# A change to a kernel

A Trainium2 kernel in raw Bass. Each change is traced through the code before it is run; then its result is given, and at the end why.

## The inputs

From the reference program:

~~~python
D_MODEL = 1024
BATCH = 1
SEQ = 256
DEPTH = 1
N_HEADS_A = 8
HEAD_DIM = 64
WIDTH_A = N_HEADS_A * HEAD_DIM
IDX_HEADS = 8
IDX_DIM = 64
TOPK_MAX = 256
N_HEADS_B = 8
WIDTH_B = N_HEADS_B * HEAD_DIM
N_BUCKETS = 32
MAX_DISTANCE = 128
PEER_HEADS = 8
N_KEYS = 128
N_EXPERTS = N_KEYS * N_KEYS
PEER_QDIM = 256
PEER_HALF = PEER_QDIM // 2
PEER_TOPK = 16
Q_BLOCK = 128
TOK_CHUNK = 128
EPS = 1e-6
IN_SPLIT_SIZES = (WIDTH_A, WIDTH_A, WIDTH_A,
                  IDX_HEADS * IDX_DIM, IDX_DIM, IDX_HEADS,
                  WIDTH_B, WIDTH_B, WIDTH_B,
                  D_MODEL, D_MODEL)
IN_WIDTH = 3 * WIDTH_A + IDX_HEADS * IDX_DIM + IDX_DIM + IDX_HEADS + 3 * WIDTH_B + 2 * D_MODEL
MEM_LEN = 256
CONV_CH = D_MODEL // 4
MOBA_WIDTH = D_MODEL // 2
N_MOBA_HEADS = MOBA_WIDTH // HEAD_DIM
GLA_WIDTH = D_MODEL // 4
N_GLA_HEADS = 4
GLA_DV = GLA_WIDTH // N_GLA_HEADS
GLA_DK = GLA_DV // 2
GLA_KEY_WIDTH = N_GLA_HEADS * GLA_DK
GLA_GATE_RANK = 16
GLA_CHUNK = 64
def setup_inputs(seed=0):
    out = dict(first_inputs(seed))
    for name, value in second_inputs(seed + 1).items():
        if name != "x":
            out[name + "_2"] = value
    return out
def setup_inputs(seed=0):
    import zlib
    import numpy as np
    out = dict(_drawn_inputs(seed))
    spreads = {}
    factors = {'b_ada': 3.869,
     'norm1_g': 3.13,
     'norm2_g': 2.907,
     'sc_conv_b_2': 6.102,
     'gla_b_gate_2': 8.0,
     'gla_norm_g_2': 4.015,
     'norm_xattn_g_2': 8.0,
     'norm_mem_g_2': 7.302,
     'ffn_conv_b_2': 23.552,
     'norm_ffn_g_2': 8.0}
    for name, (base, spread) in spreads.items():
        noise = np.random.default_rng([zlib.crc32(name.encode()), seed]).standard_normal(out[name].shape)
        drawn = base * np.exp(spread * noise) if base else spread * noise
        out[name] = __import__('jax').numpy.asarray(drawn.astype(out[name].dtype))
    for name, factor in factors.items():
        out[name] = (out[name] * factor).astype(out[name].dtype)
    return out
~~~

## The kernel

This version passes the check below. Parts that the changes do not touch are left out, as marked.

~~~python
import math
from contextlib import ExitStack
import numpy as np
import concourse.bass as bass
from concourse import mybir
from concourse.alu_op_type import AluOpType as ALU
ACT = mybir.ActivationFunctionType
F32 = mybir.dt.float32
U32 = mybir.dt.uint32
F32R = mybir.dt.float32r
F16 = mybir.dt.float16
AX = mybir.AxisListType.X
T = 256
NC = 2048
UNIT = 1024
NEG = -1.0e30
LOW = -3.0e38
GONE = -3.4e38
EPS = 1e-6
# ... lines 20 to 25 stand in the diff
        self.e = e
        self.met = {}
    def wait_ge(self, sem, v):
        if self.met.get(id(sem), 0) < v:
            self.e.wait_ge(sem, v)
            self.met[id(sem)] = v
class Tally:
    def __init__(self, sem):
        self.sem = sem
# ... lines 35 to 39 left out
class Jobs:
# ... lines 41 to 44 left out
    def step(self, n=3):
# ... lines 46 to 51 left out
def flat(ap):
    return ap.rearrange("p a b -> p (a b)")
def tri3(ap, n):
    return ap.rearrange("p (a b) -> p a b", a=n)
class Plan:
    def __init__(self):
        self.units = []
        self.part = {}
        self.at = {}
    def add(self, name, n, where, kind="split"):
        for _ in range(n):
            j = self.part.get(name, 0)
            self.part[name] = j + 1
            self.at[name, j] = len(self.units)
            self.units.append((name, j, where, kind))
    def slots(self, sets):
        n = len(self.units)
        turn, last, uses = {}, {}, {}
        self.slot, self.use, self.slot_prev = [0] * n, [0] * n, [None] * n
        for i, (_, _, where, _) in enumerate(self.units):
# ... lines 72 to 76 left out
    def buffers(self, ring_of, lead_of, late, free):
        n = len(self.units)
        self.buf, self.buf_prev = [None] * n, [None] * n
        self.hi_no, self.raw_no = [0] * n, [0] * n
        last, at, hi, raw = {}, {}, 0, 0
        order, newest, before = {}, None, ()
        for i, (_, _, _, kind) in enumerate(self.units):
            if kind == "raw":
                raw += 1
                self.raw_no[i] = raw
                continue
            hi += 1
            self.hi_no[i] = hi
            ring = ring_of(i)
            if ring not in order:
                known = sorted((x for x in ring if x in before and x != newest), key=last.get)
                new = [x for x in ring if x not in before]
                order[ring] = ([x for x in new if x in free] + known + [x for x in ring if x == newest]
                               + [x for x in new if x not in free])
                before = ring
            k = at.get(ring, 0)
            at[ring] = k + 1
            b = newest = order[ring][k % len(ring)]
            self.buf[i], self.buf_prev[i] = b, last.get(b)
            last[b] = i
        self.hi_at, self.lo_at = [[] for _ in range(n)], [[] for _ in range(n)]
        m = 0
        for i in range(n):
            while m < n and m <= i + lead_of(i) and (self.buf_prev[m] is None or self.buf_prev[m] < i):
                if self.units[m][3] != "raw":
                    self.hi_at[i].append(m)
                    self.lo_at[late.get(m, min(i + 1, m) if m > i else i)].append(m)
                m += 1
            assert m > i, i
    def lows(self, on_pool):
        self.lo_pool = [k != "raw" and on_pool(i) for i, (_, _, _, k) in enumerate(self.units)]
        self.lo_no = [0] * len(self.units)
        v = g = 0
        for i, (_, _, _, k) in enumerate(self.units):
# ... lines 116 to 123 left out
    def products(self, stages):
# ... lines 125 to 130 left out
        for s in stages:
# ... lines 132 to 157 left out
            else:
                _, name = s
                n += 1
                self.block_no[name, taken[name]] = n
# ... lines 162 to 169 stand in the diff
            P.add(nm, 1, "far")
            P.add("w_ada", 1, "far", "raw")
    P.add("w_pa", 4, "far")
# ... lines 173 to 177 left out
    P.add("w2_mq", 1, "four")
    for nm, k in [("w2_mq", 3), ("w2_mk", 4), ("w2_lr", 1), ("w2_mv", 4), ("w2_gk", 2), ("w2_gv", 2),
                  ("w2_cc", 2), ("w2_ch", 2), ("w2_cb", 2), ("w2_go", 2), ("w2_o", 8), ("w2_xl", 1), ("w2_xq", 2), ("w2_xv", 2), ("w2_xo", 2), ("w_up", 43), ("w_dn", 22)]:
# ... lines 181 to 202 stand in the diff
    P.products(
        [("lin", "w_qi", 4, 8), ("one", "w_ki"), ("lin", "w_qb", 4, 8), ("lin", "w_kb", 4, 8), ("nat", "w_vb", 512),
         ("lin", "w_qa", 4, 8), ("lin", "w_ka", 4, 8), ("nat", "w_va", 512), ("lin", "w_g", 16, 8), ("lin", "w_pb", 8, 4),
# ... lines 206 to 211 left out
EVAC = [("w_qi", 2, "A", 1), ("w_ki", 1, "A", 3), ("w_qb", 2, "A", 1), ("w_kb", 2, "A", 1), ("w_vb", 2, "A", 1),
        ("w_qa", 2, "A", 1), ("w_ka", 2, "A", 1), ("w_va", 2, "A", 1), ("w_g", 8, "A", 1), ("w_pb", 4, "V", 1), ("w_pa", 4, "V", 1),
        ("w_o", 4, "V", 2), ("w_pq", 8, "A", 1), ("u", 64, "A", 1), ("w2_xk", 1, "A", 1), ("fn", 4, "V", 2),
# ... lines 215 to 221 stand in the diff
        ring = RINGS.get(name, (0, 1))
        for p in range(blocks):
# ... lines 224 to 239 left out
def square_row(q, k):
    return ROW[k % 4] if q in (0, 3) or k == 0 else (3, 4, 0)[(k - 1) % 3]
def adds_before(q):
    return sum(ADDS[:q])
def sums_before(q):
    return sum(SUMS[:q])
# ... lines 246 to 266 left out
def build(nc, A, out, scratch, x_kept):
    with ExitStack() as ctx:
        V, S, G, TE, SP = nc.vector, nc.scalar, nc.gpsimd, nc.tensor, nc.sync
        P = stream_plan()
        U = P.units
        EV = evac_counts()
        bank_of, att_bank = block_banks(), attention_banks()
        def sb(name, shape, dt=F32, where=ctx):
            return where.enter_context(nc.sbuf_tensor(name, shape, dt))
        def sem(name):
            return ctx.enter_context(nc.semaphore(name))
        ringb = sb("ringb", [128, 4, UNIT])
        split = sb("split", [128, 3, 2, UNIT], F32R)
        xT = sb("xT", [128, 8, T])
        mod = sb("mod", [128, 48])
        H_all = sb("H", [128, 16 + 16 * T], F32R)
        H = H_all[:, 0:16 * T].rearrange("p (z k t) -> p z k t", z=2, k=8)
        cst = sb("cst", [128, 768])
        vecs = sb("vecs", [128, A["vecs"].shape[1]])
        sm = sb("sm", [128, 160])
        sb("gap6", [128, 16])
        rT = sb("rT", [128, 5, T])
        banks = []
        for i in (0, 1, 2, 3, 4, 6, 7):
            bank = ctx.enter_context(nc.psum_tensor(f"bank{i}", [128, 1024 if i == 4 else 512], F32))
            banks += [bank[:, 0:512], bank[:, 512:1024]] if i == 4 else [bank]
            if i == 4:
                cond_ps = bank[:, :]
        with ExitStack() as ph:
            far = sb("far", [128, 3, UNIT], where=ph)
            PA = sb("PA", [128, 20624], where=ph)
            Yb = sb("Yb", [128, 2, 4, T], F32R, where=ph)
            Ya = sb("Ya", [128, 2, 4, T], F32R, where=ph)
            sb("gap0", [128, 16], where=ph)
            zbuf = sb("zbuf", [128, 2, 3, 384], where=ph)
# ... lines 302 to 307 stand in the diff
        with ExitStack() as ph:
            sb("gap5", [128, 3 * UNIT + 16], where=ph)
            U1_all = sb("U1", [128, 2, 8, T + 64], F32R, where=ph)
        far2 = sb("far2", [128, 6, UNIT])
        with ExitStack() as ph:
            sb("gap1", [128, 16], where=ph)
            Ym = sb("Ym", [128, 2, 8, T], F32R, where=ph)
            MH = sb("MH", [128, 2, 8, T], F32R, where=ph)
# ... lines 316 to 325 left out
        def pieces(t, *sizes):
            at, got = 0, []
# ... lines 328 to 332 left out
        ident, ones, tri_gt = cst[:, 0:128], cst[:, 128:256], cst[:, 256:384]
        up_strict, bd64, iota = cst[:, 384:512], cst[:, 512:640], cst[:, 640:768]
        up2 = up_strict.rearrange("p (o i) -> p o i", o=1).broadcast_to((128, 2, 128))
        qiT, kiT, qaT, kaT, va, qbT, kbT, vb, sg, bm, madd, relw, sc_a = pieces(
# ... lines 337 to 339 left out
        relb, wk = relw[:, 0:2048], relw[:, 2048:2304]
        xs3 = tri3(relb, 8)
# ... lines 342 to 347 stand in the diff
        def diagonals(z):
            return tri3(z, 3)[:, 0:3:2, :]
# ... lines 350 to 362 left out
        skt = PR[:, 80 * 256:80 * 256 + 2048]
        cpn = rT[:, 4, :]
# ... lines 365 to 371 stand in the diff
        t_col = [rt[:, i, :].bitcast(F16).rearrange("p (a i b) -> p a i b", a=2, b=2) for i in range(2)]
        iota2 = rt[:, 2, 0:128].bitcast(F16).rearrange("p (i b) -> p i b", b=2)
# ... lines 374 to 380 left out
        fn, s2 = sc_b[:, 0:2048], sc_b[:, 2048:2304]
        gf2 = tri3(sc_g[:, 0:1024], 8)
        uv = tri3(uT, 2)
        xqT = ctmp
# ... lines 385 to 391 stand in the diff
            return (bufs2 if n >= XL0 else bufs1)[P.buf[n]]
        VO = A["voff"]
        def vec(name, j, n=1):
            o = VO[name] + j
            return vecs[:, o:o + n]
        slot_in = [sem(f"slot_in{i}") for i in range(13)]
        vecs_in, cst_in, x_in, oh_in, rb_in, sk_in, mem_in, bmm_in, wg_in, bg_in, gc_in = (
# ... lines 399 to 404 stand in the diff
            sem(n) for n in ("sq_done", "sq_add", "sq_sum", "rt_done", "nw_done", "r_done", "n_t", "n_hi", "n_lo", "n_keep"))
        sq_pair = sem("sq_pair")
# ... lines 407 to 410 left out
        b_rep, b_mm, b_cp = sem("b_rep"), sem("b_mm"), sem("b_cp")
# ... lines 412 to 424 left out
        g_p, g_a, g_v, g_g = sem("g_p"), sem("g_a"), sem("g_v"), sem("g_g")
        cv_z, cv_c, cv_hi, cv_lo = sem("cv_z"), sem("cv_c"), sem("cv_hi"), sem("cv_lo")
# ... lines 427 to 433 stand in the diff
            return (ev_a if eng == "A" else ev_v, n)
        eps = sm[:, 124:125]
# ... lines 436 to 438 left out
        def recip(q):
            return banks[2][:, T:2 * T] if q == 3 else rT[:, 0, :] if q == 4 else banks[7][:, T:2 * T]
# ... lines 441 to 444 left out
        first_pq = [banks[bank_of["w_pq", c]] for c in (0, 2)]
        shift1 = mod[:, 24:32].rearrange("p (k o) -> p k o", o=1).broadcast_to((128, 8, 2))
# ... lines 447 to 453 stand in the diff
        def bias_m(h, t, W):
            a = 0 if t == 0 else 128
# ... lines 456 to 466 left out
        def tensor_program(t):
            jobs = Jobs()
            freed = [None] * 8
            st = {"pos": 0}
            def mm(o, l, r, start, stop):
                return TE.matmul(o, l, r, start=start, stop=stop, skip_group_check=True)
            def mm3(o, l, r, start, stop):
                mm(o, l[0], r[0], start, False)
                mm(o, l[0], r[1], False, False)
                return mm(o, l[1], r[0], False, stop)
            def claim(b):
                if freed[b]:
                    t.wait_ge(*freed[b])
                return banks[b]
            def unit(name, conc=3):
                while U[st["pos"]][0] == "w_ada":
                    st["pos"] += 1
                n = st["pos"]
                assert U[n][0] == name, (U[n], name)
                st["pos"] += 1
                jobs.step(conc)
                if P.lo_pool[n]:
                    t.wait_ge(lo_g, P.lo_no[n])
                else:
                    t.wait_ge(lo_v, P.lo_no[n])
                return buf(n)
# ... lines 493 to 556 left out
            def one(name, rhs, need, p=0):
                wh, wl = unit(name)
                b = bank_of[name, p]
                claim(b)
                for k in range(8):
                    need(k)
                    last = mm3(banks[b][:, 0:T], (wh[:, k * 128:(k + 1) * 128], wl[:, k * 128:(k + 1) * 128]), rhs(k), k == 0, k == 7)
                last.then_inc(pe_done, 1)
                freed[b] = evac(name, p)
# ... lines 566 to 572 left out
            def sum_up(q, src, first, last):
                mm(banks[7][:, 0:T], ones, src, first, last).then_inc(sq_sum, 1)
# ... lines 575 to 583 left out
            def attend(att, need, need_v=None):
# ... lines 585 to 587 left out
                def scores(p):
# ... lines 589 to 592 left out
                    for i in range(2):
                        for it in two:
                            pair, tt, par = its[it]
                            W = 128 * att["nk"](tt)
# ... lines 597 to 603 left out
                def turned(it):
                    pair, tt, par = its[it]
                    nk = att["nk"](tt)
                    L, _, _ = lane(att, it)
# ... lines 608 to 653 left out
                    turned(it)
                    yield
# ... lines 656 to 665 stand in the diff
                    t.wait_ge(oh_in, 16)
                    t.wait_ge(b_rep, h + 1)
                    mm(o[:, 0:384], ohs[:, 512 + 128 * h:640 + 128 * h], ohs[:, 0:384], True, True).then_inc(b_mm, 1)
                    freed[bias_bank[h]] = (b_cp, h + 1)
            def spread_cond():
                t.wait_ge(c_one, 1)
                t.wait_ge(cond_done, 1)
# ... lines 673 to 696 stand in the diff
                last.then_inc(wi_t, 1)
                freed[b] = (wi_v, 1)
                for tt in range(2):
                    W = 128 * (tt + 1)
                    for g in range(2):
                        for par in range(2):
                            claim(index_bank[2 * g + par])
                        t.wait_ge(*evac("w_qi", 1))
                        t.wait_ge(*evac("w_ki", 0))
                        for i in range(2):
# ... lines 707 to 1067 left out
        def scalar_program(s):
            jobs = Jobs()
            st = {"pos": 0}
            def splits():
                for m in P.hi_at[st["pos"]]:
                    s.wait_ge(slot_in[P.slot[m]], 16 * P.use[m])
                    if P.buf_prev[m] is not None:
                        s.wait_ge(pe_done, P.unit_no[P.buf_prev[m]])
                    if P.buf[m] == 7:
                        s.wait_ge(c_lo, 128)
                    elif m >= XL0 and P.buf[m] >= 3:
                        s.wait_ge(ev_v, EV["w2_o" if P.buf[m] < 5 else "w2_xo", 3][1])
                    S.copy(buf(m)[0], slots[P.slot[m]]).then_inc(hi_done, 1)
                st["pos"] += 1
            def unit(name, conc=3):
                while U[st["pos"]][0] == "w_ada":
                    splits()
                assert U[st["pos"]][0] == name, (U[st["pos"]], name)
                splits()
                jobs.step(conc)
            def units(name, n, conc=3):
                for _ in range(n):
                    unit(name, conc)
# ... lines 1091 to 1093 left out
            def copy_out(name, p, dst, width=512, rows=128):
                S.copy(dst, take_out(name, p)[0:rows, 0:width]).then_inc(ev_a, 1)
            def lin_copy(name, ncols, dst):
                for p in range(ncols // 2):
                    units(name, 2)
                    copy_out(name, p, dst[:, p * 512:(p + 1) * 512])
# ... lines 1100 to 1105 left out
            def square(q, k, src):
                if k == 0 and q:
                    if q != 5:
# ... lines 1109 to 1118 stand in the diff
                S.activation(square_at(q, k), src, ACT.Square, scale=1.0 / 32).then_inc(sq_done, 1)
            def high(q, j):
                both, n = unscaled(q)
                s.wait_ge(c_half, 4)
                S.activation(both[:, 0, j, :], xT[:, j, :], ACT.Identity, scale=gain_of(q, j)).then_inc(un_hi, 1)
            def squares(q, name):
                def later(c):
# ... lines 1126 to 1131 left out
                    if q == 1:
                        for i in (2 * c, 2 * c + 1):
                            S.activation(U1[:, 0, i, 0:T], xT[:, i, :], ACT.Identity, scale=sm[:, 24 + i:25 + i]).then_inc(q_hi, 1)
# ... lines 1135 to 1161 left out
            def norm(*a, **k):
                for _ in norm_steps(*a, **k):
                    pass
            def attend(att, first_need):
                its = items(att)
                i0 = att["i0"]
                def exps(it):
                    pair, tt, par = its[it]
                    W = 128 * att["nk"](tt)
                    L, _, stt = lane(att, it)
                    if att["bias"]:
                        s.wait_ge(a_mx, i0 + it + 1)
                        src, scale = L[:, :, 0:W], 1.0
                    else:
                        s.wait_ge(a_ng, it + 1)
                        src, scale = tri3(banks[att_bank[i0 + it, "s"]][:, :], 2)[:, :, 0:W], 0.125
                    for i in range(2):
                        S.activation(L[:, i, 0:W], src[:, i, :], ACT.Exp, bias=stt[:, i:i + 1], scale=scale,
                                     accum_out=stt[:, 4 + i:5 + i]).then_inc(a_e, 1)
                def turned(it):
                    pair, tt, par = its[it]
                    W = 128 * att["nk"](tt)
# ... lines 1184 to 1190 left out
                def heads_out(it):
                    if it % 4 == 3:
                        s.wait_ge(a_av, i0 + it + 1)
                        for i in range(2):
                            j = att["y0"] + 2 * (it // 4) + i
                            S.copy(att["Y"][:, 0, j, :], banks[2 + i][:, 0:T]).then_inc(a_yh, 1)
                n = len(its)
                for k in range(n + 4):
# ... lines 1199 to 1205 left out
                        exps(k)
                    if 0 <= k - 3 < n:
# ... lines 1208 to 1241 stand in the diff
                S.copy(kiT[64 * par:64 * par + 64, :], o[0:64, 0:T]).then_inc(ev_a, 1)
            def index_steps():
                yield
                q = 0
                for tt in range(2):
                    W = 128 * (tt + 1)
# ... lines 1248 to 1550 left out
            for c in range(22):
# ... lines 1552 to 1557 left out
                for j in range(2 if c < 21 else 1):
                    i = 2 * c + j
                    S.activation(ftmp[:, c % 4, j * 256:(j + 1) * 256], o[:, j * T:(j + 1) * T], ACT.Identity, bias=vec("f_b", i),
                                 scale=vec("f_w", 88 + i)).then_inc(f_id, 1)
# ... lines 1562 to 1570 left out
        def vector_program(v):
            jobs = Jobs()
            st = {"pos": 0, "low": 0, "ada": 0, "past": 0}
            def lows_until(n):
                while st["low"] < n:
                    for m in P.lo_at[st["low"]]:
                        if not P.lo_pool[m]:
                            hi, lo = buf(m)
                            v.wait_ge(hi_done, P.hi_no[m])
                            V.tensor_tensor(lo, slots[P.slot[m]], hi.bitcast(F32), ALU.subtract).then_inc(lo_v, 1)
                    st["low"] += 1
# ... lines 1582 to 1586 left out
            def mod_part(g):
                c = 8 * PARTS[g - 1]
                v.wait_ge(ada_done, 8 * g)
                v.wait_ge(vecs_in, 16)
                V.tensor_tensor(mod[:, c:c + 8], made[:, 8 * g - 8:8 * g], vec("b_ada", c, 8), ALU.add).then_inc(mod_done, 1)
            def ada_add(n):
                a = st["ada"]
                st["ada"] += 1
                w = slots[P.slot[n]]
# ... lines 1596 to 1605 stand in the diff
                    mod_part(st["past"] // 8)
                lows()
                if st["ada"] == st["past"]:
                    ada_add(n)
                st["past"] += 1
            def unit(name, conc=3, ahead=False):
                while U[st["pos"]][0] == "w_ada":
                    ada_unit()
                assert U[st["pos"]][0] == name, (U[st["pos"]], name)
                lows()
                if st["pos"] < len(U) and U[st["pos"]][0] == "w_ada":
                    ada_add(st["pos"])
                if ahead:
                    lows_ahead()
                jobs.step(conc)
            def units(name, n, conc=3):
                for _ in range(n):
                    unit(name, conc)
# ... lines 1624 to 1637 left out
            def norm_steps(i, src, gain, shift=None):
                both = MH if i == 2 else H
# ... lines 1640 to 1653 left out
            def norm(*a, **k):
                for _ in norm_steps(*a, **k):
                    pass
# ... lines 1657 to 1674 left out
            def attend(att, first_need):
                its = items(att)
                i0, l0 = att["i0"], att["l0"]
                def soft(it):
                    pair, tt, par = its[it]
                    W = 128 * att["nk"](tt)
                    L, _, stt = lane(att, it)
                    L = L[:, :, 0:W]
# ... lines 1683 to 1690 left out
                        V.scalar_tensor_tensor(out=L, in0=o, scalar=0.125, in1=att["bias"](4 * pair + par, tt, W),
                                               op0=ALU.mult, op1=ALU.add).then_inc(a_l, 1)
# ... lines 1693 to 1698 left out
                def weigh(it):
                    pair, tt, par = its[it]
                    W = 128 * att["nk"](tt)
# ... lines 1702 to 1713 left out
                            V.tensor_tensor(att["Y"][:, 1, j, :], banks[2 + i][:, 0:T], att["Y"][:, 0, j, :].bitcast(F32), ALU.subtract).then_inc(a_yl, 1)
# ... lines 1715 to 1725 left out
                for k in range(n + 4):
                    if k + 1 < n:
                        soft(k + 1)
                    if k < n:
                        weigh(k)
# ... lines 1731 to 1740 stand in the diff
            v.wait_ge(vecs_in, 16)
            gains = vecs[:, VO["norm1_g"]:VO["final_norm_g"] + 8]
            V.tensor_scalar(gains, gains, -0.5, None, ALU.mult).then_inc(c_half, 1)
            V.tensor_scalar(vec("gla_norm_g", 0), vec("gla_norm_g", 0), -0.5, None, ALU.mult).then_inc(c_half, 1)
            v.wait_ge(c_half, 2)
            V.scalar_tensor_tensor(out=g4, in0=vec("final_g", 0, 8), scalar=4.0, in1=vec("final_g", 0, 8), op0=ALU.mult, op1=ALU.mult).then_inc(c_half, 1)
# ... lines 1747 to 1770 stand in the diff
                v.wait_ge(wi_t, 1)
                V.tensor_scalar(tri3(sm[:, 48:64], 2), tri3(banks[3][:, 0:256], 2)[:, :, 64:72], (64 ** -0.5) * (8 ** -0.5), None, ALU.mult).then_inc(wi_v, 1)
                for tt in range(2):
                    W = 128 * (tt + 1)
# ... lines 1775 to 1857 left out
            for c in range(4):
# ... lines 1859 to 1861 left out
                v.wait_ge(*evac("w_g", 4 + c))
# ... lines 1863 to 1867 left out
            for c in range(4):
# ... lines 1869 to 1871 left out
                V.tensor_tensor(g, o[:, :], g, ALU.mult).then_inc(ev_v, 1)
                v.wait_ge(*evac("w_pa", c))
# ... lines 1874 to 1880 stand in the diff
            v.wait_ge(mod_prep, 4)
            def low1(tiles):
                for j in tiles:
                    v.wait_ge(q_hi, j + 2)
                    V.scalar_tensor_tensor(out=U1[:, 1, j, 0:T], in0=xT[:, j, :], scalar=sm[:, 24 + j:25 + j], in1=U1[:, 0, j, 0:T].bitcast(F32),
                                           op0=ALU.mult, op1=ALU.subtract).then_inc(q_lo, 1)
            for c in range(4):
                units("w_o", 2)
                if c == 0:
                    v.wait_ge(q_hi, 1)
                    V.tensor_tensor(U1[:, 1, :, T:T + 2], shift1, U1[:, 0, :, T:T + 2].bitcast(F32), ALU.subtract).then_inc(q_lo, 1)
# ... lines 1892 to 2117 left out
                V.tensor_tensor(tri3(mqT[:, p * 512:(p + 1) * 512], 2), tri3(take_out("w2_mq", p), 2),
                                s2.rearrange("p (a t) -> p a t", a=1).broadcast_to((128, 2, T)), ALU.mult).then_inc(ev_v, 1)
# ... lines 2120 to 2306 left out
        def gpsimd_program(g):
            jobs = Jobs()
            st = {"pos": 0}
            def units(n):
                for _ in range(n):
                    for m in P.lo_at[st["pos"]]:
                        if P.lo_pool[m]:
                            hi, lo = buf(m)
                            g.wait_ge(hi_done, P.hi_no[m])
                            G.tensor_tensor(lo, slots[P.slot[m]], hi.bitcast(F32), ALU.subtract).then_inc(lo_g, 1)
                    st["pos"] += 1
                    jobs.step()
            def all_units(name):
                units(P.part[name])
            def add_steps(q):
                acc = squares_sum
                for k in range(1, ADDS[q] + 1):
# ... lines 2324 to 2326 left out
                    G.tensor_tensor(acc, acc if k > 1 else rT[:, square_row(q, 0), :], rT[:, square_row(q, k), :], ALU.add).then_inc(sq_add, 1)
                    yield
# ... lines 2329 to 2341 stand in the diff
            g.wait_ge(skew_out, 16 * 8)
            for h in range(8):
                fl = scratch[h].rearrange("p n -> (p n)")
                src = fl[127:127 + 128 * 383].rearrange("(p n) -> p n", n=383)
                G.dma_start(bm3[:, h, 128:384], src[:, 0:256]).then_inc(skew_in, 16)
            for tt in range(2):
                W = 128 * (tt + 1)
# ... lines 2349 to 2456 left out
def constants():
    p = np.arange(128)
    f = np.float32
    cst = np.concatenate([
        np.eye(128), np.ones((128, 128)), (p[:, None] > p[None, :]), (p[None, :] > p[:, None]),
        (p[:, None] // 64 == p[None, :] // 64), np.broadcast_to(p[None, :], (128, 128))], 1).astype(f)
    oh = np.zeros((32, 384), f)
# ... lines 2464 to 2480 left out
def tiles(w, kt, per):
# ... lines 2482 to 2484 left out
def rows(w, width):
    kk = NC // width
    a = w.reshape(8 // kk, kk, 128, width).transpose(0, 2, 1, 3)
    return np.ascontiguousarray(a.reshape(8 // kk, 128, NC))
# ... lines 2489 to 2501 stand in the diff
    A["w_ki"] = tiles(pad(np.concatenate([part[4], part[5]], 1), 128), 8, 1)
    A["w_va"], A["w_vb"] = rows(part[2], 512), rows(part[8], 512)
    A["w_qb"], A["w_kb"] = tiles(part[6], 8, 2), tiles(part[7], 8, 2)
    A["w_g"] = tiles(np.concatenate([part[9], part[10]], 1), 8, 2)
    A["w_pa"], A["w_pb"] = tiles(f["w_proj_a"][0], 4, 4), tiles(f["w_proj_b"][0], 4, 4)
    A["w_o"] = tiles(f["w_out"][0], 8, 2)
    A["w_pq"] = tiles(f["peer_wq"][0], 8, 2)
# ... lines 2509 to 2516 left out
    A["w2_mq"], A["w2_mk"], A["w2_mv"] = tiles(p2[3], 8, 2), tiles(p2[4], 8, 2), rows(p2[5], 512)
# ... lines 2518 to 2523 left out
    A["w2_xk"], A["w2_xl"], A["w2_xv"] = tiles(kv[:, 0:128], 8, 1), tiles(kv[:, 128:256], 8, 1), rows(kv[:, 256:512], 256)
    A["w2_xo"] = tiles(f["xattn_wo_2"][0], 2, 8)
    def ag(a):
        x, y = a[:, :2752], a[:, 2752:]
        both = np.concatenate([x[:, :2688].reshape(-1, 21, 1, 128), y[:, :2688].reshape(-1, 21, 1, 128)], 2).reshape(-1, 5376)
        return pad(np.concatenate([both, x[:, 2688:], y[:, 2688:]], 1), 5632)
    A["w_up"] = tiles(ag(f["ffn_w_up_2"][0]), 8, 2)
# ... lines 2531 to 2557 left out
    A, feeds = {}, {}
    for name, a in arrays.items():
        A[name] = nc.dram_tensor(f"in_{name}", a.shape, mybir.dt.from_np(a.dtype), kind="ExternalInput").ap()
# ... lines 2561 to 2569 left out
~~~

## The check

Each version is built for the chip and then run in the instruction-level simulator with its race detector on. The run must end, and the outputs must be finite and agree with the reference within bounds. A version can fail by a data race, a semaphore race, a deadlock, NaN or inf, wrong values, a read of memory that it has not written, or a refusal by the build. The simulator fills memory that was never written with NaN and refuses most reads of bytes that still belong to an earlier tile.

## Change 1, to the kernel above

~~~diff
--- before.py
+++ after.py
@@ -20,6 +20,9 @@
 UP16 = 32768.0
 DOWN16 = 1.0 / 32768.0
 PARTS = (1, 0, 2, 3, 4, 5)
+START = ["w_ada", "w_ada", "w_qi"] * 4 + ["w_ada"] * 4 + ["w_ki"] + ["w_ada"] * 4
+FIRST = [((0, 1, 2), (0, 1)), "table", ((0, 1, 2), (2,)), "table", ((3,), (0, 1, 2)), "table", ((0, 1, 2, 3), (3,)), "table",
+         ((4,), (0, 1, 2, 3)), "table", ((5,), (0, 1, 2, 3)), ((0, 1, 2, 3, 4, 5), (4,)), "table", ((6,), range(5)), ((7,), range(5))]
 UNSCALED_UP = 2
 class Port:
     def __init__(self, e):
@@ -162,8 +165,9 @@
                 unit_end(name)
 def stream_plan():
     P = Plan()
-    P.add("w_ada", 16, "far", "raw")
-    for nm, k in [("w_qi", 4), ("w_ki", 1), ("w_qb", 4), ("w_kb", 4), ("w_vb", 4)]:
+    for nm in START:
+        P.add(nm, 1, "far", "raw" if nm == "w_ada" else "split")
+    for nm, k in [("w_qb", 4), ("w_kb", 4), ("w_vb", 4)]:
         P.add(nm, k, "far")
     for nm, k in [("w_qa", 4), ("w_ka", 4), ("w_va", 4), ("w_g", 16), ("w_pb", 4)]:
         for _ in range(k):
@@ -181,22 +185,23 @@
         P.add(nm, k, "far2")
     P.slots({"far": range(7), "four": range(4), "far2": list(range(7, 13)) + list(range(4))})
     QA0 = P.at["w_qa", 0]
-    PQ0, U0, PA0, UP0, QI0 = P.at["w_pq", 0], P.at["u", 0], P.at["w_pa", 0], P.at["w_up", 0], P.at["w_qi", 0]
+    PQ0, U0, PA0, UP0, QB0 = P.at["w_pq", 0], P.at["u", 0], P.at["w_pa", 0], P.at["w_up", 0], P.at["w_qb", 0]
     XK0 = P.at["w2_xk", 0]
     XL0 = P.at["w2_xl", 0]
+    ring_start = (0, 1, 2, 3, 8, 9, 10)
     ring4, ring3, ring3x, ring6, ring7 = tuple(range(4)), tuple(range(3)), (0, 1, 2, 7), (0, 1, 2, 7, 3, 4), (0, 1, 2, 7, 3, 4, 5)
     def ring_of(i):
-        return ring7 if i >= UP0 else ring6 if i >= XL0 else ring3x if i >= XK0 else ring3 if i >= PQ0 + 4 else ring4
+        return ring7 if i >= UP0 else ring6 if i >= XL0 else ring3x if i >= XK0 else ring3 if i >= PQ0 + 4 else ring4 if i >= QB0 + 2 else ring_start
     def lead_of(i):
-        return 0 if i < QI0 - 1 else 4 if QA0 - 2 <= i < PA0 else 3 if i < PQ0 + 3 else 2 if i < XK0 - 2 else 3 if i < XL0 else 4 if i < XL0 + 2 else 5 if i < UP0 else 6
-    P.buffers(ring_of, lead_of, {QI0 + 2: QI0 + 1}, (7,))
+        return 0 if i < QB0 - 2 else 2 if i == QB0 - 2 else 4 if QA0 - 2 <= i < PA0 else 3 if i < PQ0 + 3 else 2 if i < XK0 - 2 else 3 if i < XL0 else 4 if i < XL0 + 2 else 5 if i < UP0 else 6
+    P.buffers(ring_of, lead_of, {}, (7,))
     first = [P.at["w_pq", j] for j in range(4)] + [P.at["w2_xq", j] for j in range(2)] + list(range(UP0, UP0 + 4))
     O0, DN6 = P.at["w2_o", 0], P.at["w_dn", 6]
     busy = [P.at["v", 92], P.at["v", 95], UP0 + 4]
     def on_pool(i):
         if i in first or i in busy or O0 <= i < UP0 or i >= DN6:
             return False
-        if QI0 <= i < QI0 + 2:
+        if i < QB0:
             return True
         return i >= UP0 and i % 3 == 0
     P.lows(on_pool)
@@ -215,7 +220,7 @@
         ("w2_mq", 2, "V", 1), ("w2_mk", 2, "A", 1), ("w2_lr", 1, "A", 1), ("w2_mv", 2, "A", 1), ("w2_gk", 1, "A", 1), ("w2_gv", 2, "A", 1),
         ("w2_cc", 1, "A", 1), ("w2_ch", 1, "V", 1), ("w2_cb", 1, "V", 1), ("w2_go", 1, "A", 1), ("w2_o", 4, "V", 2), ("w2_xl", 1, "A", 1), ("w2_xq", 2, "V", 1), ("w2_xv", 1, "A", 1),
         ("w2_xo", 4, "V", 2), ("w_dn", 4, "V", 2)]
-RINGS = {"w_pq": (4, 5, 6), "u": (4, 5, 6, 7), "w2_xk": (6,), "w2_xl": (4, 5), "w2_xv": (2,), "fn": (4, 5, 0, 1), "w2_mq": (4, 5), "w_vb": (2, 3), "w2_mv": (2, 3), "w_up": (0, 1, 2, 3), "w_dn": (4, 5)}
+RINGS = {"w_ki": (2,), "w_pq": (4, 5, 6), "u": (4, 5, 6, 7), "w2_xk": (6,), "w2_xl": (4, 5), "w2_xv": (2,), "fn": (4, 5, 0, 1), "w2_mq": (4, 5), "w_vb": (2, 3), "w2_mv": (2, 3), "w_up": (0, 1, 2, 3), "w_dn": (4, 5)}
 def block_banks():
     out, n = {}, 0
     for name, blocks in [e[:2] for e in EVAC] + [("w_up", 22)]:
@@ -302,6 +307,9 @@
             split1 = sb("split1", [128, 1, 2, UNIT], F32R, where=ph)
             cond = sb("cond", [128, 2 * UNIT], where=ph)
         with ExitStack() as ph:
+            sb("gap7", [128, 3 * UNIT + 1312], where=ph)
+            split6 = sb("split6", [128, 2, UNIT], F32R, where=ph)
+        with ExitStack() as ph:
             PR = sb("PR", [128, 128 * 256], where=ph)
             cpw = sb("cpw", [128, 640], where=ph)
             rt = sb("rt", [128, 3, 256], where=ph)
@@ -342,6 +350,8 @@
         ohs = sc_a[0:32, :]
         cond_row, ones_row = sc_a[0:1, 1536:2560], sc_a[0:1, 2560:2688]
         cond_all, made = cond[:, 0:UNIT], cond[:, UNIT:UNIT + 48]
+        made_first, ones_first = banks[3][:, 448:464], bm[:, 0:256]
+        scaled_x = [banks[6][:, i * T:(i + 1) * T] for i in range(2)]
         zs = [flat(zbuf[:, i, :, :]) for i in range(2)] + [relw[:, 0:1152], relw[:, 1152:2304]]
         zs = [[z[:, i * 384:(i + 1) * 384] for i in range(3)] for z in zs]
         U1 = U1_all[:, :, :, 0:T + 2]
@@ -365,7 +375,7 @@
         xTf = flat(xT[:, :, :])
         cp2, cpa = tri3(cpw[:, 0:256].bitcast(U32), 2), cpw[:, 256:384].bitcast(U32)
         gp = tri3(cpw[:, 0:512].bitcast(F16), 4)
-        tb = [z.bitcast(F16) for z in (flat(rT[:, 0:4, :]), xTf[:, 0:1024], xTf[:, 1024:2048])]
+        tb = [z.bitcast(F16) for z in (flat(rT[:, 0:4, :]), xTf[:, 32:1056], xTf[:, 1056:2048])]
         io16 = tb[0][:, 0:2048]
         t_row = [z[:, 0:512].rearrange("p (a i b) -> p a i b", a=2, b=2) for z in tb]
         t_gate = [z[:, 512:1536].rearrange("p (z a i b) -> p z a i b", z=2, a=2, b=2) for z in tb]
@@ -385,7 +395,8 @@
         slots = [ringb[:, i, :] for i in range(4)] + [far[:, i, :] for i in range(3)] + [far2[:, i, :] for i in range(6)]
         bufs = [(split[:, i, 0, :], split[:, i, 1, :]) for i in range(3)]
         last_buf = [(split5[:, 0, :], split5[:, 1, :])]
-        bufs1 = bufs + [(split1[:, 0, 0, :], split1[:, 0, 1, :])] + 3 * [None] + last_buf
+        bufs1 = bufs + [(split1[:, 0, 0, :], split1[:, 0, 1, :])] + 3 * [None] + last_buf + [
+            (flat(Y[:, 0, :, :]), flat(Y[:, 1, :, :])) for Y in (Yb, Ya)] + [(split6[:, 0, :], split6[:, 1, :])]
         bufs2 = bufs + [(split4[:, i, 0, :], split4[:, i, 1, :]) for i in range(4)] + last_buf
         XL0 = P.at["w2_xl", 0]
         def buf(n):
@@ -399,6 +410,7 @@
             sem(n) for n in ("vecs_in", "cst_in", "x_in", "oh_in", "rb_in", "sk_in", "mem_in", "bmm_in", "wg_in", "bg_in", "gc_in"))
         skew_out, skew_in, y_out = sem("skew_out"), sem("skew_in"), sem("y_out")
         hi_done, lo_v, lo_g, pe_done, ev_a, ev_v = (sem(n) for n in ("hi_done", "lo_v", "lo_g", "pe_done", "ev_a", "ev_v"))
+        one_done, m_sc, m_sh = sem("one_done"), sem("m_sc"), sem("m_sh")
         c_in, c_one, cond_done, cond_mm, cond_cp = (sem(n) for n in ("c_in", "c_one", "cond_done", "cond_mm", "cond_cp"))
         ada_done, mod_done, mod_prep = (sem(n) for n in ("ada_done", "mod_done", "mod_prep"))
         sq_done, sq_add, sq_sum, rt_done, nw_done, r_done, n_t, n_hi, n_lo, n_keep = (
@@ -427,7 +439,7 @@
         f_g = sem("f_g")
         f_id, f_t1, f_t2, f_e, f_x, f_hi, f_lo = (sem(n) for n in ("f_id", "f_t1", "f_t2", "f_e", "f_x", "f_hi", "f_lo"))
         cum_bank = ((6, 7, 4, 5), (6, 7, 2, 3))
-        bias_bank = (0, 1, 2, 3, 6, 0, 1, 2)
+        bias_bank = 8 * (3,)
         index_bank = (6, 7, 4, 5)
         def evac(name, p):
             eng, n = EV[name, p]
@@ -447,7 +459,7 @@
         squares_sum = rT[:, 2, :]
         sq3 = tri3(fn, 8)
         def square_at(q, k):
-            return sq3[:, k - 4, :] if q == 3 and k >= 4 else rT[:, square_row(q, k), :]
+            return xs3[:, k, :] if q == 0 else sq3[:, k - 4, :] if q == 3 and k >= 4 else rT[:, square_row(q, k), :]
         def bias_a(h, t, W):
             a = 0 if t == 0 else 128
             return bm3[:, h:h + 3:2, a:a + W]
@@ -656,10 +668,8 @@
                 for p in range(n // 2):
                     values(p)
             def keep_busy(n):
-                t.wait_ge(cst_in, 16)
-                o = claim(3)
                 for _ in range(n):
-                    mm(o[:, 0:T], ident, cst[:, 0:T], True, True)
+                    mm(banks[7][:, 0:T], ones_first[:, 0:128], ones_first, True, True)
             def bias_tables(heads):
                 for h in heads:
                     o = claim(bias_bank[h])
@@ -673,24 +683,43 @@
                 for i in range(2):
                     last = mm(banks[4 + i][:, :], ones_row, cond_row[:, i * 512:(i + 1) * 512], True, True)
                 last.then_inc(cond_mm, 1)
+            t.wait_ge(one_done, 1)
+            keep_busy(7)
             spread_cond()
-            bias_tables(range(8))
-            claim(7)
-            t.wait_ge(cst_in, 16)
+            keep_busy(3)
+            bias_tables((0, 1))
+            keep_busy(3)
             for k in range(8):
                 t.wait_ge(sq_done, k + 1)
-                sum_up(0, rT[:, square_row(0, k), :], k == 0, k == 7)
-            freed[7] = (n_t, 8)
-            keep_busy(10)
-            t.wait_ge(cond_cp, 2)
-            freed[4] = freed[5] = (ada_done, 16)
+                mm(banks[7][:, 0:T], ones_first[:, 0:128], xs3[:, k, :], k == 0, k == 7).then_inc(sq_sum, 1)
             mh = normed(0)
-            lin("w_qi", 4, hk, mh, both=True)
-            one("w_ki", hk, mh)
+            first = [n for n, u in enumerate(U[0:len(START)]) if u[0] != "w_ada"]
+            place = [(banks[bank_of["w_qi", j // 2]], j % 2) if j < 4 else (banks[bank_of["w_ki", 0]], 0) for j in range(5)]
+            tables = iter(range(2, 8))
+            for step in FIRST:
+                if step == "table":
+                    bias_tables((next(tables),))
+                    continue
+                for k in step[0]:
+                    mh(k)
+                    for j in step[1]:
+                        n, (o, half) = first[j], place[j]
+                        t.wait_ge(lo_g, P.lo_no[n])
+                        wh, wl = buf(n)
+                        last = mm3(o[:, half * T:(half + 1) * T], (wh[:, k * 128:(k + 1) * 128], wl[:, k * 128:(k + 1) * 128]), hk(k),
+                                   k == 0 and half == 0, k == 7)
+                        if k == 7:
+                            last.then_inc(pe_done, 1)
+            st["pos"] = len(START)
+            for b, by in ((bank_of["w_qi", 0], evac("w_qi", 0)), (bank_of["w_qi", 1], evac("w_qi", 1)), (bank_of["w_ki", 0], evac("w_ki", 0)),
+                          (4, (ada_done, 16)), (5, (ada_done, 16)), (6, (n_lo, 8)), (7, (n_t, 8))):
+                freed[b] = by
             def index_steps():
                 yield
                 b = 3
                 claim(b)
+                t.wait_ge(cst_in, 16)
+                t.wait_ge(cond_cp, 2)
                 t.wait_ge(*evac("w_ki", 0))
                 for tt in range(2):
                     last = TE.transpose(banks[b][:, 128 * tt:128 * tt + 128], wk[:, 128 * tt:128 * tt + 128], ident)
@@ -1109,10 +1138,8 @@
                         root_table()
                     s.wait_ge(sq_sum, sums_before(q))
                     s.wait_ge(n_lo, 8 * scaled_before(q))
-                if k >= 4:
-                    if q == 0:
-                        s.wait_ge(sq_sum, sums_before(q) + k - 3)
-                    elif q == 3:
+                if k >= 4 and q:
+                    if q == 3:
                         s.wait_ge(fn_t, 4)
                     else:
                         s.wait_ge(sq_add, adds_before(q) + k - 3)
@@ -1208,34 +1235,62 @@
                         heads_out(k - 3)
                     yield
             S.dma_start(cond_row, A["c_row"]).then_inc(c_in, 16)
+            S.dma_start(ohs[:, 384:392], A["rel_bias"]).then_inc(rb_in, 16)
+            S.dma_start(ohs[:, 0:384], A["oh"]).then_inc(oh_in, 16)
             S.dma_start(vecs[:, :], A["vecs"]).then_inc(vecs_in, 16)
-            S.dma_start(ohs[:, 0:384], A["oh"]).then_inc(oh_in, 16)
-            S.dma_start(ohs[:, 384:392], A["rel_bias"]).then_inc(rb_in, 16)
+            S.dma_start(xT[:, :, :], A["xT"]).then_inc(x_in, 16)
             s.wait_ge(c_in, 16)
             S.activation(cond_row, cond_row, ACT.Silu).then_inc(cond_done, 1)
-            s.wait_ge(slot_in[P.slot[3]], 16 * P.use[3])
-            S.dma_start(cst[:, :], A["cst"]).then_inc(cst_in, 16)
-            S.dma_start(xT[:, :, :], A["xT"]).then_inc(x_in, 16)
             s.wait_ge(c_eps, 1)
             S.activation(sm[:, 125:126], eps, ACT.Abs_reciprocal_sqrt)
             def bias_tables(heads):
                 for h in heads:
                     s.wait_ge(b_mm, h + 1)
                     S.copy(sg[:, 384 * h:384 * h + 384], banks[bias_bank[h]][:, 0:384]).then_inc(b_cp, 1)
-            bias_tables(range(8))
+            def high_of(n):
+                while st["pos"] <= n:
+                    splits()
+            def shifted(tiles):
+                for k in tiles:
+                    s.wait_ge(ada_done, 2 * k + 2)
+                    s.wait_ge(vecs_in, 16)
+                    S.activation(mod[:, k:k + 1], made_first[:, 2 * k + 1:2 * k + 2], ACT.Identity, bias=vec("b_ada", k)).then_inc(m_sh, 1)
+                    s.wait_ge(n_t, k + 1)
+                    s.wait_ge(m_sh, k + 1)
+                    S.activation(H[:, 0, k, :], scaled_x[k % 2], ACT.Identity, bias=mod[:, k:k + 1]).then_inc(n_hi, 1)
+            w_first = [P.at["w_qi", j] for j in range(4)] + [P.at["w_ki", 0]]
+            bias_tables((0,))
             s.wait_ge(x_in, 16)
             for k in range(8):
                 square(0, k, xT[:, k, :])
+            bias_tables((1,))
+            high_of(w_first[0])
             root(0)
-            for _ in range(16):
-                splits()
-            s.wait_ge(mod_done, 2)
-            norm(0, shift=lambda j: mod[:, j:j + 1])
+            high_of(w_first[1])
+            shifted((0, 1))
+            high_of(w_first[2])
+            shifted((2,))
+            bias_tables((2,))
+            shifted((3,))
+            bias_tables((3,))
+            high_of(w_first[3])
+            bias_tables((4,))
             s.wait_ge(cond_mm, 1)
             for i in range(2):
                 S.copy(cond_all[:, i * 512:(i + 1) * 512], banks[4 + i][:, :]).then_inc(cond_cp, 1)
-            lin_copy("w_qi", 4, qiT)
-            unit("w_ki")
+            shifted((4,))
+            bias_tables((5,))
+            shifted((5,))
+            high_of(w_first[4])
+            bias_tables((6,))
+            shifted((6,))
+            S.dma_start(cst[:, :], A["cst"]).then_inc(cst_in, 16)
+            high_of(len(START) - 2)
+            shifted((7,))
+            bias_tables((7,))
+            high_of(len(START) - 1)
+            for p in range(2):
+                copy_out("w_qi", p, qiT[:, p * 512:(p + 1) * 512])
             o = take_out("w_ki", 0)
             S.copy(wk, o[:, 0:T]).then_inc(ev_a, 1)
             for par in range(2):
@@ -1596,10 +1651,12 @@
                 v.wait_ge(slot_in[P.slot[n]], 16 * P.use[n])
                 if a < 16:
                     v.wait_ge(cond_mm, 1)
+                    row, to = cond_ps, made_first
                 else:
                     v.wait_ge(cond_cp, 2)
-                V.scalar_tensor_tensor(out=w, in0=w, scalar=1.0, in1=cond_ps if a < 16 else cond_all, op0=ALU.mult, op1=ALU.mult,
-                                       accum_out=made[:, a:a + 1]).then_inc(ada_done, 1)
+                    row, to = cond_all, made
+                V.scalar_tensor_tensor(out=w, in0=w, scalar=1.0, in1=row, op0=ALU.mult, op1=ALU.mult,
+                                       accum_out=to[:, a:a + 1]).then_inc(ada_done, 1)
             def ada_unit():
                 n = st["pos"]
                 if st["past"] >= 24 and st["past"] % 8 == 0:
@@ -1731,10 +1788,6 @@
                     if 0 <= k - 3 < n:
                         heads_out(k - 3)
                     yield
-            def scaled(tiles):
-                for j in tiles:
-                    V.scalar_tensor_tensor(out=xs3[:, j, :], in0=xT[:, j, :], scalar=sm[:, 24 + j:25 + j], in1=recip(0),
-                                           op0=ALU.mult, op1=ALU.mult).then_inc(n_t, 1)
             V.memset(ones_row, 1.0).then_inc(c_one, 1)
             V.memset(eps, EPS).then_inc(c_eps, 1)
             V.memset(eps2, EPS * EPS).then_inc(c_eps, 1)
@@ -1747,24 +1800,53 @@
             V.scalar_tensor_tensor(out=gfm, in0=vec("final_g", 0, 8), scalar=-2.0, in1=vec("norm_mix_g", 0, 8), op0=ALU.mult, op1=ALU.mult).then_inc(c_half, 1)
             b1 = vec("b_ada", 8, 8)
             V.tensor_scalar(b1, b1, 1.0, None, ALU.add).then_inc(mod_prep, 1)
-            for _ in range(16):
-                ada_unit()
+            raw = [n for n, u in enumerate(U) if u[0] == "w_ada"]
+            def ada(k, z):
+                ada_add(raw[2 * k + z])
+            def scale(k):
+                v.wait_ge(ada_done, 2 * k + 1)
+                v.wait_ge(mod_prep, 1)
+                V.tensor_scalar(sm[:, 24 + k:25 + k], made_first[:, 2 * k:2 * k + 1], b1[:, k:k + 1], vec("norm1_g", k), ALU.add, ALU.mult).then_inc(m_sc, 1)
+            def scaled(k):
+                v.wait_ge(m_sc, k + 1)
+                if k >= 2:
+                    v.wait_ge(n_lo, k - 1)
+                V.scalar_tensor_tensor(out=scaled_x[k % 2], in0=xT[:, k, :], scalar=sm[:, 24 + k:25 + k], in1=recip(0),
+                                       op0=ALU.mult, op1=ALU.mult).then_inc(n_t, 1)
+            def low_of(k):
+                v.wait_ge(n_hi, k + 1)
+                v.wait_ge(m_sh, k + 1)
+                V.scalar_tensor_tensor(out=H[:, 1, k, :], in0=scaled_x[k % 2], scalar=mod[:, k:k + 1],
+                                       in1=H[:, 0, k, :].bitcast(F32), op0=ALU.add, op1=ALU.subtract).then_inc(n_lo, 1)
+            ada(0, 0)
+            ada(0, 1)
+            scale(0)
+            ada(1, 0)
+            ada(1, 1)
+            scale(1)
+            ada(2, 0)
+            v.wait_ge(x_in, 16)
             root(0)
-            v.wait_ge(mod_prep, 1)
-            V.tensor_tensor(made[:, 0:8], made[:, 0:8], b1, ALU.add).then_inc(mod_prep, 1)
-            mod_part(2)
-            v.wait_ge(mod_prep, 2)
-            V.tensor_tensor(sm[:, 24:32], made[:, 0:8], vec("norm1_g", 0, 8), ALU.mult).then_inc(mod_done, 1)
-            v.wait_ge(mod_done, 2)
-            for j in range(10):
-                if j < 8:
-                    scaled((j,))
-                if j >= 2:
-                    v.wait_ge(n_hi, j - 1)
-                    V.scalar_tensor_tensor(out=H[:, 1, j - 2, :], in0=xs3[:, j - 2, :], scalar=mod[:, j - 2:j - 1],
-                                           in1=H[:, 0, j - 2, :].bitcast(F32), op0=ALU.add, op1=ALU.subtract).then_inc(n_lo, 1)
-            units("w_qi", 4)
-            unit("w_ki")
+            scaled(0)
+            scaled(1)
+            scale(2)
+            ada(2, 1)
+            low_of(0)
+            scaled(2)
+            low_of(1)
+            low_of(2)
+            for k in range(3, 8):
+                ada(k, 0)
+                scale(k)
+                if k in (5, 7):
+                    low_of(k - 1)
+                scaled(k)
+                ada(k, 1)
+                if k not in (4, 6):
+                    low_of(k)
+            st["past"] = 16
+            st["pos"] = len(START)
+            lows_until(len(START))
             xc = Tally(x_c)
             def index_steps():
                 yield
@@ -1874,7 +1956,7 @@
                 V.tensor_tensor(g, g, gb, ALU.add).then_inc(mg_sum, 1)
                 v.wait_ge(mg_hi, c + 1)
                 V.tensor_tensor(flat(H[:, 1, 2 * c:2 * c + 2, :]), g, flat(H[:, 0, 2 * c:2 * c + 2, :]).bitcast(F32), ALU.subtract).then_inc(mg_lo, 1)
-            v.wait_ge(mod_done, 5)
+            v.wait_ge(mod_done, 3)
             V.tensor_scalar(sm[:, 32:40], mod[:, 32:40], 1.0, None, ALU.add).then_inc(mod_prep, 1)
             v.wait_ge(mod_prep, 3)
             V.tensor_tensor(sm[:, 24:32], sm[:, 32:40], vec("norm2_g", 0, 8), ALU.mult).then_inc(mod_prep, 1)
@@ -2329,13 +2411,13 @@
             def adds(q):
                 for _ in add_steps(q):
                     pass
+            G.memset(ones_first, 1.0).then_inc(one_done, 1)
             g.wait_ge(rb_in, 16)
             for h in range(8):
                 G.tensor_copy(ohs[:, 512 + 128 * h:640 + 128 * h], ohs[:, 384 + h:385 + h].broadcast_to((32, 128))).then_inc(b_rep, 1)
-            st["pos"] = P.at["w_qi", 0]
-            units(1)
-            fourth = P.at["w_qi", 3]
-            g.wait_ge(slot_in[P.slot[fourth]], 16 * P.use[fourth])
+            units(len(START))
+            seventh = P.at["w_qb", 1]
+            g.wait_ge(slot_in[P.slot[seventh]], 16 * P.use[seventh])
             for h in range(8):
                 g.wait_ge(b_cp, h + 1)
                 G.dma_start(scratch[h], sg[:, 384 * h:384 * h + 384]).then_inc(skew_out, 16)
@@ -2489,13 +2571,14 @@
 def cols(v):
     v = v.reshape(-1)
     return v.reshape(-1, 128).T
+BLOCKS = [8 * z + k for k in range(8) for z in range(2)] + list(range(16, 48))
 def lay_out(i):
     f = {k: np.asarray(v) for k, v in i.items()}
     A = {}
     w = f["w_in"][0]
     o = np.cumsum([0, 512, 512, 512, 512, 64, 8, 512, 512, 512, 1024, 1024])
     part = [w[:, o[n]:o[n + 1]] for n in range(11)]
-    A["w_ada"] = np.ascontiguousarray(f["w_ada"][0].T.reshape(6, 8, 128, 1024)[list(PARTS)].reshape(48, 128, 1024))
+    A["w_ada"] = np.ascontiguousarray(f["w_ada"][0].T.reshape(6, 8, 128, 1024)[list(PARTS)].reshape(48, 128, 1024)[BLOCKS])
     A["c_row"] = np.ascontiguousarray(f["c"].reshape(1, 1024))
     A["w_qa"], A["w_ka"], A["w_qi"] = tiles(part[0], 8, 2), tiles(part[1], 8, 2), tiles(part[3], 8, 2)
     pad = lambda a, n: np.concatenate([a, np.zeros((a.shape[0], n - a.shape[1]), a.dtype)], 1)
~~~

### Trace

1. The hunks, in order.
 - START and FIRST are new lists. The plan now interleaves `w_ada` with `w_qi` and `w_ki` (START has 21 entries).
 - `ring_start` is (0,1,2,3,8,9,10), with new leads, and low halves before QB0 go to GpSimd.
 - `w_ki` goes to bank 2. `split6` is a new tensor behind `gap7`.
 - `made_first` is `banks[3][:, 448:464]`, `ones_first` is `bm[:, 0:256]`, and `scaled_x` is the two halves of bank 6. The `xTf` slices in `tb` start 32 columns later.
 - `bufs1` gains Yb, Ya and split6 as 8 to 10. New semaphores are `one_done`, `m_sc` and `m_sh`. Every `bias_bank` entry is 3.
 - `square_at` for q = 0 uses `xs3`, and `keep_busy` uses bank 7.
 - The tensor start is rewritten around FIRST, and the scalar start around `high_of` and `shifted`.
 - `ada_add` picks its row and its target. The vector start is rewritten: the `made` addition, `mod_part(2)` and the batched gain product go.
 - `v.wait_ge(mod_done, 5)` becomes 3. The GpSimd start is rewritten. `A["w_ada"]` is reordered by BLOCKS.

2. Buffers. The split units before QB0+2 are w_qi 0..3, w_ki, w_qb 0 and w_qb 1, seven in all. They take bufs 0, 1, 2, 3, 8, 9, 10 once each, so none has a `buf_prev`. Then ring4 starts: newest is 10, known sorted by last use is 0, 1, 2, 3, and w_qb 2 takes buf 0 after w_qi 0. Yb and Ya rows flatten to 4·256 = 1024, which is UNIT. split6 starts 3072 + 1312 columns into the phase, hence at PA column 1312, and covers 2048 columns. The sizes in `pieces` are left out, so its neighbours cannot be named.

3. Accumulation bits. Does half 1 in a bank start on set bits? j=0, k=0 starts bank 0 and clears the whole bank; j=1, k=0 has start False on cleared columns and overwrites. j=2 starts bank 1 in the third FIRST entry, and j=3 first runs in `((0, 1, 2, 3), (3,))`, after it. j=4 starts bank 2 in `((0, 1, 2, 3, 4, 5), (4,))`. Every j sees k = 0..7 once, and at k=7 pe_done rises in order j = 0..4. The Trainium skill says on its PSUM page that a start clears the bank's bits and not its data, so `made_first` survives bias matmuls in bank 3. This closes.

4. `ones_first`. GpSimd writes it and raises one_done; TensorE waits `one_done` 1. The later DMA into `bm3` follows `g.wait_ge(b_cp, h + 1)` up to 8, and tables 2..7 are issued on TensorE after the last read of `ones_first`; matmuls complete in program order. Closed.

5. `scaled_x`, two halves of bank 6. Reuse: `scaled(2)` waits n_lo 1, `scaled(7)` waits n_lo 6. In the loop, k=5 calls `low_of(4)` before `scaled(5)`, which needs n_lo 4, already issued; k=7 needs `low_of(5)`, issued at k=5. The low order is 0,1,2,3,4,5,6,7: k=4 skips, k=5 does 4 then 5, k=6 skips, k=7 does 6 then 7. So bytes are ordered. ScalarE may read one half while VectorE writes the other, in one bank.

6. Bank sharing by different engines. TensorE writes table columns 0:384 of bank 3 while `ada_add` writes column 448+a of it, and ScalarE copies cond from banks 4 and 5 while VectorE still reads `cond_ps`. No line orders these. The PSUM page says any two engines in one bank and quadrant at once collide on the chip. Whether the check reports a collision of disjoint bytes or of two reads is not shown. This stays an open risk.

7. Start-up order on the two sides. ScalarE `shifted(k)` waits ada_done 2k+2 and n_t k+1; VectorE issues ada(k,1) after scaled(k) without waiting on n_hi k+1 first, and `low_of(k)` after it for k ≥ 3. For k=0, ada_done 2 comes early. For k=2, `ada(2, 1)` raises ada_done to 6 before `low_of(0)`. For k=4, low_of(4) follows ada(5,0), which needs only its slot. The printed waits do not form a cycle here. BLOCKS puts scale block k at 2k and shift block k at 2k+1, matching `made_first[:, 2 * k]` and `2 * k + 1`.

8. Counts of `mod_done`. Before: mod_part(2) gave 1, the gain product 2, then mod_part(3), (4), (5) gave 3, 4, 5, and the wait was 5. After: the first two are gone, so mod_part(5) gives 3, and the wait is 3. Consistent.

9. Counts of `mod_prep`. Did the removal take increments here too? Before:
 - `V.tensor_scalar(b1, b1, 1.0, None, ALU.add).then_inc(mod_prep, 1)` gave 1.
 - `V.tensor_tensor(made[:, 0:8], made[:, 0:8], b1, ALU.add).then_inc(mod_prep, 1)` gave 2, followed by `v.wait_ge(mod_prep, 2)`.
 - `V.tensor_scalar(sm[:, 32:40], ...).then_inc(mod_prep, 1)` gave 3, guarded by `v.wait_ge(mod_prep, 3)`.
 - The product into `sm[:, 24:32]` gave 4, guarded by `v.wait_ge(mod_prep, 4)`.

 After: b1 gives 1. `scale` only waits on 1 and raises `m_sc`. The `made` line is deleted. `sm[:, 32:40]` gives 2, and the unchanged `v.wait_ge(mod_prep, 3)` stands next on VectorE's queue.

10. Can anything else raise it to 3? The next printed increment is the product into `sm[:, 24:32]`, on VectorE behind that wait. An unprinted unchanged increment earlier would have let the old wait of 3 pass before `sm[:, 32:40]` was written, leaving the read unguarded in a version that passes; so the old count was exact. `Port.wait_ge` drops only values already waited for, and VectorE has waited for 1. The wait is emitted and stays at 2.

11. Consequence. VectorE stops before the second norm's gains, `low1` never runs, `q_lo` stays short, and the other engines wait behind it.

12. Weighing. The missing `mod_prep` increment is certain on every schedule. The shared PSUM banks of steps 5 and 6 come earlier in time but rest on whether disjoint accesses are reported. The forecast is a hang at `v.wait_ge(mod_prep, 3)`.

Verdict before the run: it deadlocks (chance of passing: 4 in 100).

### Result

The version failed with a data race.

~~~text
PsumBankConflict: PSUM bank conflict (core 0): DVE WRITE(bank3) and the earlier PE WRITE(bank3) both use PSUM bank 3, partitions 0-31, and nothing orders them: the earlier instruction is PE instruction #13 and engine DVE is only synchronized with PE instructions through #9.
Prior Instruction I-1048 :  PE Matmult wait:S[b_rep]>=1 out=[dt.float32@bank3_set:[[512, 128], [1, 384]]] in=[dt.float32@PA_set+17280:[[20624, 32], [1, 384]], dt.float32@PA_set+17792:[[20624, 32], [1, 128]]] start_tensor_calc=True stop_tensor_calc=True tile_size=(32, 128) tile_position=(0, 0)  update:S[b_mm]++1
Current Instruction I-12035 : DVE TensorScalarPtr wait:S[cond_mm]>=1 out=[dt.float32@ringb_set:[[4096, 128], [1, 1024]], dt.float32@bank3_set+448:[[512, 128], [1, 1]]] in=[dt.float32@ringb_set:[[4096, 128], [1, 1024]], 1, dt.float32@bank4_set:[[1024, 128], [1, 1024]]] op0=AluOpType.mult reverse0=False op1=AluOpType.mult reverse1=False apply_transpose=False is_tensor_scalar_addr=False is_scalar_tensor_tensor=True is_tensor_tensor_scan=False negate_second_output=False  update:S[ada_done]++1
~~~

## Trying a fix

Step 6 found it: PE #13, I-1048, writes bank3 columns 0:384; DVE, synchronized through PE #9, writes `made_first` at 448. SBUF targets and ordered reads cure steps 5 and 6. Steps 8 and 9's old counts must return, since left-out waits likely use them.

~~~diff
--- before.py
+++ after.py
@@ -351,6 +351,6 @@
         cond_row, ones_row = sc_a[0:1, 1536:2560], sc_a[0:1, 2560:2688]
         cond_all, made = cond[:, 0:UNIT], cond[:, UNIT:UNIT + 48]
-        made_first, ones_first = banks[3][:, 448:464], bm[:, 0:256]
-        scaled_x = [banks[6][:, i * T:(i + 1) * T] for i in range(2)]
+        made_first, ones_first = made[:, 0:16], bm[:, 0:256]
+        scaled_x = [xs3[:, i, :] for i in range(2)]
         zs = [flat(zbuf[:, i, :, :]) for i in range(2)] + [relw[:, 0:1152], relw[:, 1152:2304]]
         zs = [[z[:, i * 384:(i + 1) * 384] for i in range(3)] for z in zs]
@@ -1276,7 +1276,4 @@
             high_of(w_first[3])
             bias_tables((4,))
-            s.wait_ge(cond_mm, 1)
-            for i in range(2):
-                S.copy(cond_all[:, i * 512:(i + 1) * 512], banks[4 + i][:, :]).then_inc(cond_cp, 1)
             shifted((4,))
             bias_tables((5,))
@@ -1288,4 +1285,7 @@
             high_of(len(START) - 2)
             shifted((7,))
+            s.wait_ge(cond_mm, 1)
+            for i in range(2):
+                S.copy(cond_all[:, i * 512:(i + 1) * 512], banks[4 + i][:, :]).then_inc(cond_cp, 1)
             bias_tables((7,))
             high_of(len(START) - 1)
@@ -1800,5 +1800,7 @@
             V.scalar_tensor_tensor(out=gfm, in0=vec("final_g", 0, 8), scalar=-2.0, in1=vec("norm_mix_g", 0, 8), op0=ALU.mult, op1=ALU.mult).then_inc(c_half, 1)
             b1 = vec("b_ada", 8, 8)
-            V.tensor_scalar(b1, b1, 1.0, None, ALU.add).then_inc(mod_prep, 1)
+            for j in range(4):
+                bj = b1[:, 2 * j:2 * j + 2]
+                V.tensor_scalar(bj, bj, 1.0, None, ALU.add).then_inc(mod_prep if j < 2 else mod_done, 1)
             raw = [n for n, u in enumerate(U) if u[0] == "w_ada"]
             def ada(k, z):
@@ -1806,5 +1808,6 @@
             def scale(k):
                 v.wait_ge(ada_done, 2 * k + 1)
-                v.wait_ge(mod_prep, 1)
+                v.wait_ge(mod_prep, 2)
+                v.wait_ge(mod_done, 2)
                 V.tensor_scalar(sm[:, 24 + k:25 + k], made_first[:, 2 * k:2 * k + 1], b1[:, k:k + 1], vec("norm1_g", k), ALU.add, ALU.mult).then_inc(m_sc, 1)
             def scaled(k):
@@ -1957,5 +1960,5 @@
                 v.wait_ge(mg_hi, c + 1)
                 V.tensor_tensor(flat(H[:, 1, 2 * c:2 * c + 2, :]), g, flat(H[:, 0, 2 * c:2 * c + 2, :]).bitcast(F32), ALU.subtract).then_inc(mg_lo, 1)
-            v.wait_ge(mod_done, 3)
+            v.wait_ge(mod_done, 5)
             V.tensor_scalar(sm[:, 32:40], mod[:, 32:40], 1.0, None, ALU.add).then_inc(mod_prep, 1)
             v.wait_ge(mod_prep, 3)
~~~

Bank 3 now holds only tables, and bank 6 is unused at the start. The squares in `xs3` are summed before `root(0)`, so two of its rows can hold the scaled input. ScalarE copies banks 4 and 5 after `shifted((7,))` has waited for all 16 ada results. Four bias pieces restore both old counts without another tensor. The main risk is a hidden conflict or a left-out reader of these rows; a pass is somewhat more likely than not. Chance of passing: 66 in 100.

The patched version passed the check.

The pass confirms that no reported conflict, hang or wrong value is left; the patched version was not run on a chip. The patch cures the fault: `made_first` and `scaled_x` leave PSUM. It gives up the early copy of banks 4 and 5, now behind `shifted((7,))`. The `mod_prep` count had to return for the printed `v.wait_ge(mod_prep, 3)`, whatever the left-out waits use. Raising `mod_done` back to 5 was a guess at left-out waits, since step 8 found 3 consistent. That `root(0)` comes after the sums of the squares in `xs3`, which frees its rows for `scaled_x`, rests on left-out lines. No run tested that, the `mod_prep` pieces or the other moves alone.

## Why change 1 failed

The deciding rule counts bank and partitions, not bytes. The Trainium skill's PSUM page states the same: two engines must not be in one bank and quadrant at once.

Before the change `accum_out` went to `made[:, a:a + 1]`, in SBUF inside `cond`, so VectorE had no access to bank 3 that could meet a bias table.

A chip would be harmed where the two overlap in time: that page records `PSUM_COLLISION` for TensorE writes against VectorE writes, disjoint columns included, and says the colliding VectorE write is mostly dropped.

The trace in hindsight. Step 6 named the very pair ("writes column 448+a of it") and that nothing orders it, then left it as "Whether the check reports a collision of disjoint bytes or of two reads is not shown". The first run settles disjoint bytes, and the PSUM page covers both disjoint columns and reads against reads. Counting twelve matmuls before table 0 against `cond_mm`, which the ninth raises, would have placed the pair first. Step 12 then ranked the hang above it, though it knew the banks come earlier.

Step 3 settled only that the data survive the accumulation bits, not that the accesses may coincide.

Steps 9 to 11 look right: on the printed lines the missing `mod_prep` increment would hang the version, though no run shows it. The patched version lacks that fault, since two pieces of the `b1` addition raise `mod_prep` to 2 before `sm[:, 32:40]` raises it to 3.

It also lacks the bank 4 and 5 overlap, since the copies follow the wait for `ada_done` 16, and the bank 6 overlap of step 5, since `scaled_x` is now two rows of `xs3` in SBUF.

To carry over. When a change places a small operand or accumulator of one engine in spare columns of a PSUM bank that another engine writes, check that every two accesses by different engines to one 32-partition quadrant of that bank are ordered, by a wait or a chain of waits, reads and disjoint columns included. Count issued instructions against the semaphore waited for to see which pairs stay open.
